# A change to a kernel

A Trainium2 kernel in raw Bass. Each change is traced through the code before it is run; then its result is given, and at the end why.

## The inputs

From the reference program:

~~~python
D_MODEL = 1024
BATCH = 1
SEQ = 256
DEPTH = 1
CHUNK = 64
Q_BLOCK = 128
MEM_LEN = 256
EPS = 1e-6
MLA_HEADS = 4
MLA_Q_RANK = 256
MLA_KV_RANK = 128
MLA_NOPE = 64
MLA_ROPE = 32
MLA_V = 128
ROPE_THETA = 10000.0
FOX_HEADS = 4
FOX_DIM = 64
CHK_HEADS = 4
CHK_DIM = 64
CHK_LEFT = 8
BAND = (CHK_LEFT + 1) * CHUNK
REL_MAX = 128
REL_SIZE = (CHUNK - 1) + REL_MAX + 1
A_WIDTH = MLA_HEADS * MLA_V
B_WIDTH = FOX_HEADS * FOX_DIM
C_WIDTH = CHK_HEADS * CHK_DIM
MIX_WIDTH = A_WIDTH + B_WIDTH + C_WIDTH
IN_SIZES = (MLA_Q_RANK, MLA_KV_RANK, MLA_ROPE,
            B_WIDTH, B_WIDTH, B_WIDTH, FOX_HEADS,
            C_WIDTH, C_WIDTH, C_WIDTH)
IN_WIDTH = sum(IN_SIZES)
IN_SPLIT_POINTS = tuple(int(v) for v in np.cumsum(IN_SIZES)[:-1])
CROSS_HEADS = 4
CROSS_DIM = 128
CROSS_WIDTH = CROSS_HEADS * CROSS_DIM
FFN_HIDDEN = ((-(-(8 * D_MODEL) // 3) + 255) // 256) * 256
DEPTH_2 = 2
N_EVEN = (DEPTH_2 + 1) // 2
N_ODD = DEPTH_2 // 2
GM_GROUPS = 4
GM_CH = D_MODEL // 8
def setup_inputs(seed=0):
    out = dict(first_inputs(seed))
    for name, value in second_inputs(seed + 1).items():
        if name != "x":
            out[name + "_2"] = value
    return out
def setup_inputs(seed=0):
    import zlib
    import numpy as np
    out = dict(_drawn_inputs(seed))
    spreads = {}
    factors = {'norm_cross': 8.0,
     'norm_mem': 6.01,
     'norm_mix_2': 5.898,
     'norm_ffn_2': 38.6,
     'ev_g_v_2': 41.723,
     'ev_b_s_2': 30.842,
     'ev_pool_scale_2': 22.169,
     'od_lam_q1_2': 64.0,
     'od_lam_k1_2': 64.0,
     'od_lam_q2_2': 131.375,
     'od_lam_k2_2': 7.397,
     'od_g_sub_2': 200.0,
     'final_norm_2': 22.5,
     'norm_ffn': 5.046}
    for name, (base, spread) in spreads.items():
        noise = np.random.default_rng([zlib.crc32(name.encode()), seed]).standard_normal(out[name].shape)
        drawn = base * np.exp(spread * noise) if base else spread * noise
        out[name] = jnp.asarray(drawn.astype(out[name].dtype))
    for name, factor in factors.items():
        out[name] = (out[name] * factor).astype(out[name].dtype)
    return out
~~~

## The kernel

This version passes the check below. Parts that the changes do not touch are left out, as marked.

~~~python
from contextlib import ExitStack
import numpy as np
import concourse.bass as bass
from concourse import mybir
P = 128
D = 1024
KT = D // P
T = 256
NB = T // P
EPS = 1e-6
NEG = -1e30
MLA_H, NOPE, ROPE, MLA_V = 4, 64, 32, 128
# ... lines 13 to 18 left out
SUB = 2.0 ** -40
SUB_MAX = 2.0 ** 26
SUM_MAX = 3.4028234663852886e38 * SUB * SUB
# ... lines 22 to 59 left out
def program(nc, d, out, probes=None, upto=99):
    ctx = ExitStack()
    with ctx:
        def sb(name, n, dt=F32):
            return ctx.enter_context(nc.sbuf_tensor(name, [P, n], dt))
        sems = {}
        def sem(name):
            if name not in sems:
                sems[name] = ctx.enter_context(nc.semaphore(name))
            return sems[name]
# ... lines 70 to 81 left out
        def col(name, i=0, n=None):
# ... lines 83 to 92 left out
        def r3(a, n):
            return a.rearrange("p (a b) -> p a b", a=n)
# ... lines 95 to 127 left out
        ffn = Region(start_reuse)
# ... lines 129 to 139 left out
        diag_2 = two.take(D)
# ... lines 141 to 151 left out
        rt3 = r3(three.take(4 * 512), 4)
# ... lines 153 to 160 left out
        diag_3 = three.take(D)
# ... lines 162 to 194 left out
        newton = sb("newton", 32)
        shared = (("HN", NB * D), ("HT", KT * T), ("ring", SLOTS * SLOT))
        with ExitStack() as whole_floats:
            hn_flat, ht_flat, ring = [whole_floats.enter_context(nc.sbuf_tensor(name, [P, n], F32))[:, :] for name, n in shared]
        hn_r, ht_r, ring_r = [sb(f"{name}_rounded", n, F32R)[:, :] for name, n in shared]
        HN = hn_flat.rearrange("p (b n) -> p b n", b=NB)
        HT = ht_flat.rearrange("p (k t) -> p k t", k=KT)
        def norm(src, dst, segs, junk=None):
            return dict(src=src, dst=dst, segs=segs, junk=junk or dst)
        whole = [(0, D)]
        NORMS = {
# ... lines 206 to 225 left out
        ss, rms, rstd = stat[:, 0:76], stat[:, 76:152], stat[:, 152:228]
        def widths(segs):
            groups = []
            for i, (lo, hi) in enumerate(segs):
                if groups and groups[-1][2] == hi - lo:
                    groups[-1][1] += 1
                else:
                    groups.append([i, i + 1, hi - lo])
            return groups
# ... lines 235 to 287 left out
        chunk_no = {name: i for i, name in enumerate(STREAM)}
# ... lines 289 to 301 left out
        def drained(ins, name):
            ins.then_inc(sem(f"drained{tile_no[name] % 8}"), 1)
# ... lines 304 to 311 left out
        act_e = r3(hn_flat[:, 0:512], 2)
        act_l = r3(hn_r[:, 0:512], 2)
        act_h = r3(hn_r[:, 512:1024], 2)
        g2_row = hn_flat[:, 1024:2048]
        hot = hn_flat.rearrange("p (u a t n) -> p u a t n", u=2, a=2, t=GROUP)
# ... lines 317 to 319 left out
        def _(pe):
# ... lines 321 to 326 left out
            def publish(ins, name):
                ins.then_inc(sem(f"filled{tile_no[name] % 8}"), 1)
                return sem(f"filled{tile_no[name] % 8}"), tile_no[name] // 8 + 1
            def rows(chunk, name, src, w, n, nk=KT):
                for b in range(NB):
                    t = claim((name, b))
                    for k in range(nk):
                        mm = pe.matmul(t[:, 0:n], src[:, k, b * P:(b + 1) * P], w[:, k, :],
                                       start=(k == 0), stop=(k == nk - 1))
                    released[chunk] = publish(mm, (name, b))
            def turned(chunk, name, src, w, n):
                for i in range(n // 256):
                    t = claim((name, i))
                    for j in range(2):
                        for k in range(KT):
                            mm = pe.matmul(t[:, j * T:(j + 1) * T], w[:, k, i * 256 + j * P:i * 256 + (j + 1) * P],
                                           src[:, k, :], start=(k == 0), stop=(k == KT - 1))
# ... lines 344 to 351 stand in the diff
                            mm = pe.transpose(t[:, (k - i) * P:(k - i + 1) * P], n["dst"](b)[:, k * P:(k + 1) * P], ident)
                        publish(mm, (norm, b, i))
            def turn_heads(name, src, width, heads):
                for b in range(NB):
                    for i in range(0, heads, 4):
                        t = claim((name, b, i))
                        for h in range(i, i + 4):
                            mm = pe.transpose(t[0:width, (h - i) * P:(h - i + 1) * P],
                                              src[:, b, h * width:(h + 1) * width], ident)
                        publish(mm, (name, b, i))
            def scores(u):
                for half in range(2):
                    t = claim(("s", u["no"], half))
                    for m in range(2):
                        pairs = u["qk"][2 * half + m]
                        for i, (q, k) in enumerate(pairs):
                            mm = pe.matmul(t[:, m * T:(m + 1) * T], q, k, start=(i == 0), stop=(i == len(pairs) - 1))
                    publish(mm, ("s", u["no"], half))
            def turn_probs(u):
                pe.wait_ge(sem("probs"), u["no"] + 1)
                for half in range(2):
                    t = claim(("pt", u["no"], half))
# ... lines 374 to 377 left out
                    publish(mm, ("pt", u["no"], half))
            def values(u):
                pe.wait_ge(sem("probs_turned"), u["no"] + 1)
                t = claim(("o", u["no"]))
# ... lines 382 to 385 left out
                publish(mm, ("o", u["no"]))
            def attention(units):
                scores(units[0])
                scores(units[1])
                for i, u in enumerate(units):
# ... lines 391 to 450 left out
            for i in range(2):
                wait_weights(pe, ("wo", i))
# ... lines 453 to 456 left out
            pe.wait_ge(sem("h_ready"), H_READY["cross"])
# ... lines 458 to 465 left out
            wait_weights(pe, ("wco",))
# ... lines 467 to 476 left out
            pe.wait_ge(sem("h_ready"), H_READY["ffn"])
# ... lines 478 to 483 left out
            down = [claim(("down", b, half)) for b in range(NB) for half in range(2)]
# ... lines 485 to 505 left out
            def experts(l):
                turn(f"peer_{l}")
                pe.wait_ge(sem("h_ready"), H_READY[f"peer_{l}"])
# ... lines 509 to 568 left out
                pe.sem_inc(sem("expert_used"), 1)
# ... lines 570 to 582 left out
            pe.wait_ge(sem("h_ready"), H_READY["mix_0"])
# ... lines 584 to 591 left out
            spread("b_s", diag_2, 4)
# ... lines 593 to 617 left out
            spread("g1_0", hn_flat)
            for i in range(2):
                wait_weights(pe, ("evo", i))
                rows(("evo", i), ("evo", i), HT, r3(weights(("evo", i)), KT), 512)
            experts(0)
            turn("mix_1")
            pe.wait_ge(sem("h_ready"), H_READY["mix_1"])
# ... lines 625 to 635 left out
            spread("g1_1", diag_3)
            for i in range(2):
                wait_weights(pe, ("odo", i))
                rows(("odo", i), ("odo", i), HT, r3(weights(("odo", i)), KT), 512)
            experts(1)
            spread("end2", diag_3)
        @block.scalar
        def _(act):
            own = [0]
            def step(ins):
                own[0] += 1
# ... lines 647 to 668 stand in the diff
                drained(ins, name)
            def stored(name):
                last = name_of_last[0]
                i = tile_no[last]
                act.wait_ge(sem(f"drained{i % 8}"), i // 8 + 1)
                act.sem_inc(sem("stored"), 1)
            name_of_last = [None]
            def put(dst, name, func=ACT.Copy, src=None):
                store(dst, name, func, src)
                name_of_last[0] = name
            def soft(u):
                k = u["no"] % 3
                act.wait_ge(sem("maxima"), u["no"] + 1)
                for m in range(4):
                    ins = act.activation(u["p"][:, m, :], u["s"][:, m, :], ACT.Exp, bias=mx[:, k, m:m + 1], accum_out=sums[:, k, m:m + 1])
                ins.then_inc(sem("probs"), 1)
            def put_probs(u):
                for half in range(2):
                    put(u["pt"][:, 2 * half:2 * half + 2].rearrange("p m a q -> p (m a q)"), ("pt", u["no"], half))
                i = tile_no[("pt", u["no"], 1)]
                act.wait_ge(sem(f"drained{i % 8}"), i // 8 + 1)
                act.sem_inc(sem("probs_turned"), 1)
            def attention(units):
                soft(units[0])
                for i, u in enumerate(units):
# ... lines 694 to 698 left out
            root("mix")
            act.wait_ge(sem("mem_loaded"), 16)
            root("mem")
            act.wait_ge(sem("consts"), 48)
            act.activation(cact[:, :], col("c"), ACT.Silu).then_inc(sem("cact"), 1)
            for b in range(NB):
                put(pa[:, b, :], (("win", 0), b), src=lambda t: t[:, 0:416])
            i = tile_no[(("win", 0), 1)]
            act.wait_ge(sem(f"drained{i % 8}"), i // 8 + 1)
            root("lat")
            for i in range(2):
                put(fqk[:, 2 * i:2 * i + 2].rearrange("p a t -> p (a t)"), (("win", 1), i))
            for b in range(NB):
                put(pc[:, b, :], (("win", 2), b), src=lambda t: t[:, 0:260])
# ... lines 713 to 715 left out
            for b in range(NB):
                put(pe_[:, b, :], (("win", 4), b), src=lambda t: t[:, 0:256])
            stored("win")
            for b in range(NB):
                put(mq[:, b, :], ("mq", b), src=lambda t: t[:, 0:384])
            for half in range(2):
                for b in range(NB):
                    put(mkv[:, b, half * 384:(half + 1) * 384], ("mkv", half, b), src=lambda t: t[:, 0:384])
# ... lines 724 to 730 left out
            for name, dst in (("mq_t", mq_t), ("mk_t", mk_t)):
                for b in range(NB):
                    put(dst[0:QK, :, b * P:(b + 1) * P], (name, b, 0), src=lambda t: r3(t[0:QK, :], 4))
                    i = tile_no[(name, b, 0)]
                    act.wait_ge(sem(f"drained{i % 8}"), i // 8 + 1)
                    act.sem_inc(sem("heads_turned"), 1)
            for b in range(NB):
                put(cross_v[:, b, :], ("cv", b))
            stored("cv")
# ... lines 740 to 747 stand in the diff
            attention(ATT["cross"])
            for b in range(NB):
                put(cross_t[:, :, b * P:(b + 1) * P], ("cross_t", b, 0), src=lambda t: r3(t, 4))
# ... lines 751 to 758 stand in the diff
                put(silu_g[:, i % 2], (("gu", i), 0), ACT.Silu)
# ... lines 760 to 774 stand in the diff
                        put(pq_t[:, s:s + 2].rearrange("p a t -> p (a t)"), (("pq", l, i), j))
                    stored(f"pq_{l}_{i}")
                    for b in range(NB):
                        put(sc[:, 4 * i:4 * i + 4, b, :], (f"sc_{l}", b, i), src=lambda t: r3(t, 4))
                    stored(f"sc_{l}_{i}")
# ... lines 780 to 791 left out
                i = tile_no[("spread", f"g2_{l}", 4)]
                act.wait_ge(sem(f"drained{i % 8}"), i // 8 + 1)
                act.sem_inc(sem("g2_row"), 1)
                with act.Fori(0, TILES // 2) as i:
# ... lines 796 to 803 stand in the diff
                put(vg[:, b, :], (("ev", 1), b), ACT.Gelu)
            stored("vg")
            for b in range(NB):
                put(pl[:, b, :], (("ev", 2), b))
            put(bs_row.rearrange("p a b -> p (a b)"), ("spread", "b_s", 0))
            stored("ev")
            for g in range(0, 4, 2):
# ... lines 811 to 813 left out
                act.sem_inc(sem("pooled"), 1)
            act.wait_ge(sem("v_var"), 1)
            act.activation(bn.rearrange("p (b n) -> p b n", b=2)[:, :, 2:3], bn.rearrange("p (b n) -> p b n", b=2)[:, :, 1:2],
                           ACT.Sqrt, bias=eps).then_inc(sem("v_root"), 1)
            for i in range(0, 8, 4):
# ... lines 819 to 826 stand in the diff
                if i in (1, 3):
                    stored(f"od{i}")
            stored("od")
            act.wait_ge(sem("angles"), 1)
# ... lines 831 to 834 left out
            for a, (name, dst) in enumerate((("dq_t", dq_t), ("dk_t", dk_t))):
                for b in range(NB):
                    for h in (0, 4):
                        put(dst[:, h:h + 4, b * P:(b + 1) * P], (name, b, h), src=lambda t: r3(t, 4))
                        i = tile_no[(name, b, h)]
                        act.wait_ge(sem(f"drained{i % 8}"), i // 8 + 1)
                        act.sem_inc(sem("heads_turned"), 1)
            attention(ATT["diff"])
            act.wait_ge(sem("y_ready"), 2)
            root("sub")
            for i in range(0, 8, 4):
# ... lines 846 to 853 stand in the diff
            def step(ins):
                own[0] += 1
                ins.then_inc(sem("dve_steps"), 1)
            def settle(but=0):
                if own[0] > but:
# ... lines 859 to 876 stand in the diff
                step(dve.tensor_tensor(sq, sq, mean, ALU.mult))
                settle()
                step(dve.tensor_scalar(sq, sq, -0.5, 1.5, ALU.mult, ALU.add))
                settle()
# ... lines 881 to 917 stand in the diff
                        drained(dve.tensor_tensor(part, part, t, ALU.add), name)
                    else:
                        tmp = hn_flat[:, (2 * b + half) * 512:(2 * b + half + 1) * 512]
# ... lines 921 to 929 stand in the diff
                    t = wait_tile(dve, ("s", u["no"], half))
                    dst = u["s"][:, 2 * half:2 * half + 2, :]
                    if u["mask"] is None:
                        ins = dve.tensor_scalar(dst, r3(t, 2), u["scale"], None, ALU.mult)
                    else:
# ... lines 935 to 938 left out
                        ins = dve.scalar_tensor_tensor(out=dst, in0=r3(t, 2), scalar=u["scale"], in1=mask, op0=ALU.mult, op1=ALU.add)
                    drained(ins, ("s", u["no"], half))
                wait_own_tile(("s", u["no"], 1))
                dve.tensor_reduce(mx[:, k, :], u["s"], AX, ALU.max, negate=True).then_inc(sem("maxima"), 1)
            def weigh(u):
                k = u["no"] % 2
                dve.wait_ge(sem("probs"), u["no"] + 1)
                step(dve.reciprocal(rinv[:, k, :], sums[:, u["no"] % 3, :]))
# ... lines 947 to 952 left out
                t = wait_tile(dve, ("o", u["no"]))
                n = 4 * u["dv"]
                if u["kind"] in ("fox", "chk"):
                    dst = u["out"].rearrange("p (a b n) -> p b a n", a=2, b=2)
                    src = t[:, 0:n].rearrange("p (b a n) -> p b a n", a=2, b=2)
                    w = w.rearrange("p (b a) -> p b a", b=2).unsqueeze(3).to_broadcast([P, 2, 2, u["dv"]])
                else:
                    dst = r3(u["out"] if u["kind"] != "diff" else dtmp[:, k, :], 4)
                    src, w = r3(t[:, 0:n], 4), bc(w, u["dv"])
                drained(dve.tensor_tensor(dst, src, w, ALU.mult), ("o", u["no"]))
                if u["kind"] == "diff":
                    wait_own_tile(("o", u["no"]))
                    pair = dtmp[:, k, :].rearrange("p (m h n) -> p h m n", h=2, m=2)
                    step(dve.tensor_tensor(r3(u["out"], 2), pair[:, :, 0, :], pair[:, :, 1, :], ALU.add))
            def attention(units):
                soft(units[0])
                soft(units[1])
                for i, u in enumerate(units):
                    if i + 2 < len(units):
                        dve.wait_ge(sem("probs"), u["no"] + 1)
                        soft(units[i + 2])
                    weigh(u)
                wait_own_tile(("o", units[-1]["no"]))
# ... lines 976 to 978 left out
            def modulation_sum():
# ... lines 980 to 987 left out
                for k in range(KT):
                    for h in range(2):
                        part, wk = acc[:, h * 256:(h + 1) * 256], w[:, k, h * 256:(h + 1) * 256]
                        if k == 0:
                            ins = dve.tensor_scalar(part, wk, cact[:, 0:1], None, ALU.mult)
                        else:
                            settle(1)
                            ins = dve.scalar_tensor_tensor(out=part, in0=wk, scalar=cact[:, k:k + 1], in1=part, op0=ALU.mult, op1=ALU.add)
                        step(ins)
                settle()
                dve.sem_inc(sem("ada_summed"), 1)
                released[name] = (sem("ada_summed"), i + 1)
            def modulation_put():
# ... lines 1001 to 1004 left out
                drained(dve.tensor_tensor(MOD[:, at_:at_ + 4], t[:, 0:4], col("ada_b", at_, 4), ALU.add), name)
# ... lines 1006 to 1017 left out
            def rotate(dst1, dst2, x1, x2, c, s, tmp):
                settle()
                for i, (x, y) in enumerate(((x1, c), (x2, s), (x1, s), (x2, c))):
                    step(dve.tensor_tensor(tmp[i], x, y, ALU.mult))
                settle()
                step(dve.tensor_tensor(dst1, tmp[0], tmp[1], ALU.subtract))
                step(dve.tensor_tensor(dst2, tmp[2], tmp[3], ALU.add))
# ... lines 1025 to 1028 left out
            scale("mix")
            gain("mix", HT, col("norm_mix"))
            dve.wait_ge(sem("masks"), 64)
            for h in range(4):
                step(dve.tensor_tensor(relb[:, :, h, :], relb[:, :, h, :], chunked, ALU.add))
            scale("mem")
            scale("lat")
            lat_g = cols[:, COLS["q_norm"][0]:COLS["q_norm"][0] + 3]
            gain("lat", lat_t, lat_g, nk=3)
            gain("mem", mem_t, col("norm_mem"))
            dve.wait_ge(sem("stored"), STORED["pc"])
            step(dve.tensor_tensor(fz[:, 0], pc[:, :, 256:260], col("f_bias").unsqueeze(1).to_broadcast([P, NB, 4]), ALU.add))
# ... lines 1041 to 1045 left out
            dve.sem_inc(sem("forget_in"), 1)
            dve.wait_ge(sem("stored"), STORED["mla"])
            for b in range(NB):
# ... lines 1049 to 1051 left out
                tmp = [r3(rtmp[:, i, :], 4) for i in range(4)]
                rotate(q[:, :, 64:80], q[:, :, 80:96], q[:, :, 64:80], q[:, :, 80:96], c, s, tmp)
# ... lines 1054 to 1056 left out
                tmp = [rtmp[:, i, 0:16] for i in range(4)]
                rotate(k[:, 0, 64:80], k[:, 0, 80:96], pa[:, b, 384:400], pa[:, b, 400:416], rot[:, b, 0:16], rot[:, b, 16:32], tmp)
# ... lines 1059 to 1062 left out
            dve.sem_inc(sem("roped"), 1)
# ... lines 1064 to 1066 left out
            for b in range(NB):
                step(dve.tensor_scalar(flb[:, b], bc(fz[:, 1, b, :], T), 8.0, None, ALU.mult))
                step(dve.tensor_scalar(nfl[:, b], bc(fz[:, 1, b, :], P), -8.0, None, ALU.mult))
            settle()
            dve.sem_inc(sem("forget"), 1)
            modulation_sum()
            attention(ATT["self"])
# ... lines 1074 to 1082 stand in the diff
            modulation_put()
            attention(ATT["cross"])
# ... lines 1085 to 1092 stand in the diff
                t = wait_tile(dve, (("gu", i), 1))
                ins = dve.tensor_tensor(act_t[:, 2 * i:2 * i + 2, :], r3(silu_g[:, i % 2], 2), r3(t, 2), ALU.mult)
                drained(ins, (("gu", i), 1))
                wait_own_tile((("gu", i), 1))
                dve.sem_inc(sem("act_ready"), 1)
                modulation_sum()
                modulation_put()
            for c in range(6):
# ... lines 1101 to 1113 stand in the diff
                        ins = dve.tensor_tensor(dst[:, b, half * 512:(half + 1) * 512], HN[:, b, half * 512:(half + 1) * 512], t, ALU.mult)
                        if b == NB - 1:
                            drained(ins, ("spread", name, 4 * half))
                        else:
# ... lines 1118 to 1127 stand in the diff
                def best_16(chains):
                    others = len(chains) - 1
                    for op in range(5):
                        for src, rest, v, at_ in chains:
                            settle(others)
                            if op == 0:
                                ins = dve.max(v[:, lo], src)
                            elif op == 1:
                                ins = dve.max_index(at_[:, lo], v[:, lo], src)
                            elif op == 2:
                                ins = dve.match_replace(rest, v[:, lo], src, 4 * NEG)
                            elif op == 3:
                                ins = dve.max(v[:, hi], rest)
                            else:
                                ins = dve.max_index(at_[:, hi], v[:, hi], rest)
                            step(ins)
                    settle()
                for i in range(4):
                    m = slice(4 * i, 4 * i + 4)
# ... lines 1147 to 1150 left out
                    step(dve.tensor_tensor(cand[:, m, 0:16], v0[:, :, 0:1].to_broadcast([P, 4, TOPK]), v1, ALU.add))
                    step(dve.tensor_tensor(cand[:, m, 16:72].rearrange("p m (i j) -> p m i j", j=8),
                                           v0[:, :, 1:8].unsqueeze(3).to_broadcast([P, 4, 7, 8]),
                                           v1[:, :, 0:8].unsqueeze(2).to_broadcast([P, 4, 7, 8]), ALU.add))
                    step(dve.tensor_tensor(cand[:, m, 72:80], v0[:, :, 8:16], v1[:, :, 0:1].to_broadcast([P, 4, 8]), ALU.add))
# ... lines 1156 to 1159 left out
                    q = slice(64 * i, 64 * i + 64)
                    p_ = fin_p[:, q]
                    row, column, whole_p = fin_f[:, 0, q], fin_f[:, 1, q], fin_f[:, 2, q]
# ... lines 1163 to 1166 left out
                    step(dve.tensor_tensor(fin_v[:, m], fin_v[:, m], bc(gsum[:, 0, m], TOPK), ALU.subtract))
# ... lines 1168 to 1170 left out
                    dve.sem_inc(sem("gate_in"), 1)
                    step(dve.tensor_scalar(row, row, -1.0, 0.0, ALU.add, ALU.max))
                    step(dve.scalar_tensor_tensor(out=column, in0=whole_p, scalar=72.0, in1=column, op0=ALU.is_lt, op1=ALU.mult))
                    settle(1)
                    step(dve.scalar_tensor_tensor(out=row, in0=whole_p, scalar=-64.0, in1=row, op0=ALU.add, op1=ALU.max))
# ... lines 1176 to 1180 left out
                    for a in range(2):
                        step(dve.tensor_tensor(r3(eq[:, a], 64), iota[:, 0:TOPK].unsqueeze(1).to_broadcast([P, 64, TOPK]),
                                               bc(fin_f[:, a, q], TOPK), ALU.is_equal))
# ... lines 1184 to 1200 left out
                dve.sem_inc(sem("chosen"), 1)
                for b in range(NB):
# ... lines 1203 to 1205 left out
                    dve.sem_inc(sem("slots"), 1)
                def one_hots(u, at_):
                    for t in range(GROUP):
                        dve.tensor_scalar(hot[:, u, 0, t, :], iota, slots_t[:, 0, bass.ds(at_ + t, 1)], None, ALU.is_equal)
                        ins = dve.tensor_scalar(hot[:, u, 1, t, :], iota, slots_t[:, 1, bass.ds(at_ + t, 1)],
                                                slots_t[:, 2, bass.ds(at_ + t, 1)], ALU.is_equal, ALU.mult)
                    ins.then_inc(sem("hot"), 1)
# ... lines 1213 to 1219 left out
                diagonal(f"g2_{l}", hn_flat, mod(l, 5))
                def high(dst, src):
                    return dve.tensor_copy(dst, src)
                def low(dst, src, h):
                    return dve.tensor_tensor(dst, src, h.bitcast(F32), ALU.subtract)
                def arrived(kind, n, turn=None):
                    s = n % E_SLOTS
                    count = 16 * (l * len(range(s, TILES, E_SLOTS)) + n // E_SLOTS + 1)
                    dve.wait_ge(sem(f"expert_{kind}{s}_arrived"), count if turn is None else turn * (16 * STEP // E_SLOTS) + count)
# ... lines 1229 to 1241 left out
                def expert(j, turn=None, more_u=True, more_v=True):
                    def at_(n, each=1):
                        return n if turn is None else turn * (STEP * each) + n
# ... lines 1245 to 1247 left out
                    g = gates[:, :, bass.ds(n, 1)].rearrange("p t o -> p (t o)") if turn is not None else gates[:, :, j]
# ... lines 1249 to 1269 left out
                    for j in range(STEP):
                        expert(j, i)
                expert(TILES - 2, more_u=False)
                split_base -= 1
                expert(TILES - 1, more_u=False, more_v=False)
                dve.wait_ge(sem("expert_used"), (l + 1) * (TILES + 1))
                for b in range(NB):
                    for half in range(2):
                        tmp = hn_flat[:, half * 512:(half + 1) * 512]
                        settle()
                        step(dve.tensor_tensor(tmp, ps[:, 2 * b + half, :], g2_row[:, half * 512:(half + 1) * 512], ALU.mult))
# ... lines 1281 to 1288 stand in the diff
            for i in range(3):
                modulation_sum()
                modulation_put()
            modulation_put()
            diagonal("b_s", diag_2, col("b_s"), 4)
# ... lines 1294 to 1305 left out
            dve.sem_inc(sem("v_var"), 1)
            dve.wait_ge(sem("v_root"), 1)
            step(dve.reciprocal(bnv[:, :, 3:4], bnv[:, :, 2:3]))
# ... lines 1309 to 1312 left out
            dve.sem_inc(sem("spatial_in"), 1)
            for g in range(0, 4, 2):
                t = wait_tile(dve, ("mixed", g))
                drained(dve.tensor_tensor(HT[:, 4 + g:6 + g, :], r3(t, 2), bc(col("pool_scale", g, 2), T), ALU.mult), ("mixed", g))
            dve.wait_ge(sem("stored"), STORED["ev"])
            for b in range(NB):
                part = HT[:, 0:4, b * P:(b + 1) * P]
                t = wait_tile(dve, ("spatial", b))
                drained(dve.tensor_tensor(part, r3(t, 4), bc(col("g_v"), P), ALU.mult), ("spatial", b))
                wait_own_tile(("spatial", b))
                step(dve.tensor_tensor(part, part, bs_row, ALU.add))
                settle()
                step(dve.tensor_tensor(part, part, ug_t[:, :, b * P:(b + 1) * P], ALU.mult))
            settle()
# ... lines 1327 to 1333 stand in the diff
            settle()
            for b in range(NB):
                step(dve.tensor_scalar(ang[:, 0, b, :], inv_f, posf[:, b:b + 1], None, ALU.mult))
            settle()
# ... lines 1338 to 1341 left out
            step(dve.tensor_scalar(ang[:, 1], ang[:, 0], float(1 / two_pi), magic, ALU.mult, ALU.add))
# ... lines 1343 to 1345 left out
            for p in (p1, p2, p3):
                step(dve.scalar_tensor_tensor(out=ang[:, 0], in0=ang[:, 1], scalar=-float(p), in1=ang[:, 0], op0=ALU.mult, op1=ALU.add))
# ... lines 1348 to 1350 left out
            step(dve.tensor_scalar(ang[:, 3], ang[:, 0], float(np.pi / 2), None, ALU.add))
# ... lines 1352 to 1354 left out
            step(dve.tensor_tensor(ang[:, 3], ang[:, 3], ang[:, 1], ALU.add))
# ... lines 1356 to 1358 left out
            dve.sem_inc(sem("angles"), 1)
# ... lines 1360 to 1362 left out
            step(dve.tensor_reduce(lam2, lam_p, AX, ALU.add))
            settle()
            dve.sem_inc(sem("lam_in"), 1)
            step(dve.memset(coef, 1.0))
            step(dve.memset(vec[:, 58:59], EPS * SUB * SUB))
            step(dve.tensor_scalar(vec[:, 56:57], col("g_sub"), 1.0 - LAM_INIT, None, ALU.mult))
            scale("mix_1")
            g = mod_gain(col("norm_mix_2", 8, 8), 1, 1)
            gain("mix_1", HT, g, mod(1, 0))
# ... lines 1372 to 1377 left out
            for a in range(2):
                dve.wait_ge(sem("stored"), STORED[f"od{2 * a + 1}"])
                for b in range(NB):
# ... lines 1381 to 1384 left out
                    rotate(y[:, :, 0:32], y[:, :, 32:64], x[:, :, 0:32], x[:, :, 32:64], c, s, [r3(rt3[:, i, :], 16) for i in range(4)])
                settle()
                dve.sem_inc(sem("roped"), 1)
# ... lines 1388 to 1390 left out
            step(dve.tensor_scalar(do, do, -SUB_MAX, None, ALU.max))
            settle()
            dve.sem_inc(sem("y_ready"), 1)
            scale("sub")
# ... lines 1395 to 1401 stand in the diff
            end_rows("end2", HN)
        @block.sync
        def _(sp):
            sp.dma_start(X.rearrange("p b n -> p (b n)"), d["x"]).then_inc(sem("x_loaded"), 16)
            sp.dma_start(cols[:, :], d["cols"]).then_inc(sem("consts"), 16)
            sp.dma_start(ident, d["perm"][:, 0:P]).then_inc(sem("consts"), 16)
            sp.dma_start(iota, d["perm"][:, P:2 * P]).then_inc(sem("consts"), 16)
            def load(i):
                name = STREAM[i]
                if i >= SLOTS:
                    s, v = released[STREAM[i - SLOTS]]
                    sp.wait_ge(s, v)
                sp.dma_start(weights(name), d["stream"][i, :, 0:SIZE.get(name, SLOT)]).then_inc(sem(f"arrived{i % SLOTS}"), 16)
            def load_experts(l):
                for j in range(SLOTS):
                    i = chunk_no[("pq", l, 3)] - j
                    s, v = released[STREAM[i]]
                    sp.wait_ge(s, v)
                base = l * TILES
                def fetch(s, src_u, src_v, scored=None, used=None):
                    if scored is not None:
                        sp.wait_ge(sem("expert_scored"), scored)
                    sp.dma_start(exp_u[:, s, :], src_u).then_inc(sem(f"expert_u{s}_arrived"), 16)
                    if used is not None:
                        sp.wait_ge(sem("expert_used"), used)
                    sp.dma_start(exp_v[:, s, :], src_v).then_inc(sem(f"expert_v{s}_arrived"), 16)
# ... lines 1428 to 1431 left out
                with sp.Fori(0, turns) as i:
# ... lines 1433 to 1438 left out
                sp.wait_ge(sem("expert_used"), (l + 1) * (TILES + 1))
            def load_keys(l):
                sp.dma_start(keys_t.rearrange("p s n -> p (s n)"), d["keys"][l]).then_inc(sem("keys_loaded"), 16)
            load(0)
            sp.dma_start(mem.rearrange("p b n -> p (b n)"), d["mem"]).then_inc(sem("mem_loaded"), 16)
            load(1)
            sp.dma_start(arena[:, 0:3 * 2 * T], d["masks"]).then_inc(sem("masks"), 16)
            sp.dma_start(rot.rearrange("p b n -> p (b n)"), d["rot"]).then_inc(sem("masks"), 16)
            sp.dma_start(relb.rearrange("p b h k -> p (b h k)"), d["rel"]).then_inc(sem("masks"), 16)
            sp.dma_start(pos_i[:, :], d["pos"]).then_inc(sem("masks"), 16)
            for i in range(2, len(STREAM)):
# ... lines 1450 to 1456 stand in the diff
                    sp.dma_start(probes[k_], src_.rearrange("p b n -> p (b n)")).then_inc(sem("dbg"), 16)
                    sp.wait_ge(sem("dbg"), 16 * [1, 2, 3, 5, 4][k_])
                if name == ("evs",):
                    sp.wait_ge(sem("x_ready"), X_READY["end1"])
                    sp.dma_start(pool_mat.rearrange("p s g t -> p (s g t)"), d["pool"]).then_inc(sem("pool_mat"), 16)
                    sp.dma_start(tri_2, d["masks"][:, 4 * T:4 * T + P]).then_inc(sem("pool_mat"), 16)
                if name == ("evs",):
                    load_keys(0)
                if name == ("od", SLOTS):
                    sp.wait_ge(sem("x_ready"), X_READY["peer_0"])
# ... lines 1467 to 1470 left out
                if name == ("pq", 0, 3):
                    sp.dma_start(causal_3.rearrange("p b k -> p (b k)"), d["masks"][:, 0:2 * T]).then_inc(sem("consts3"), 16)
                    sp.dma_start(inv_f, d["inv_f"]).then_inc(sem("consts3"), 16)
                    sp.dma_start(lam_in.rearrange("p a n -> p (a n)"), d["lam"]).then_inc(sem("consts3"), 16)
            sp.wait_ge(sem("x_ready"), X_READY["end2"])
            for b in range(NB):
# ... lines 1477 to 1483 stand in the diff
def _tiles(w):
    k, n = w.shape
    return w.reshape(k // P, P, n).transpose(1, 0, 2).reshape(P, -1)
def _layout(a):
# ... lines 1488 to 1490 left out
    w_in, ckv, gu, down = m["w_in"][0], m["w_ckv"][0], m["w_gu"][0], m["w_down"][0]
    ev, od = m["ev_w_in_2"][0], m["od_w_in_2"][0]
    for i, name in enumerate(STREAM):
        kind, j = name[0], name[1] if len(name) > 1 else 0
        c = slice(512 * j, 512 * j + 512)
# ... lines 1496 to 1503 left out
        elif kind == "wo":
# ... lines 1505 to 1507 left out
        elif kind == "wco":
# ... lines 1509 to 1511 left out
        elif kind == "down":
            t = _tiles(down[512 * j:min(512 * j + 512, FFN)])
# ... lines 1514 to 1519 left out
        elif kind == "evo":
# ... lines 1521 to 1549 left out
    for g, w in enumerate(WINDOWS):
        for t in range(T):
            lo = max(0, t + 1 - w)
# ... lines 1553 to 1580 left out
~~~

## The check

Each version is built for the chip and then run in the instruction-level simulator with its race detector on. The run must end, and the outputs must be finite and agree with the reference within bounds. A version can fail by a data race, a semaphore race, a deadlock, NaN or inf, wrong values, a read of memory that it has not written, or a refusal by the build. The simulator fills memory that was never written with NaN and refuses most reads of bytes that still belong to an earlier tile.

## Change 1, to the kernel above

~~~diff
--- before.py
+++ after.py
@@ -344,8 +344,8 @@
                     released[chunk] = publish(mm, (name, i))
             def turn(norm, nk=KT, src=None, waits=True):
                 n = NORMS[norm]
-                pe.wait_ge(sem("normed"), n["no"] + 1)
                 for b in range(NB):
+                    pe.wait_ge(sem("normed"), NB * n["no"] + b + 1)
                     for i in range(0, nk, 4):
                         t = claim((norm, b, i))
                         for k in range(i, min(i + 4, nk)):
@@ -647,22 +647,23 @@
                 ins.then_inc(sem("act_steps"), 1)
             def settle():
                 act.wait_ge(sem("act_steps"), own[0])
-            def root(name):
+            def root(name, x=None):
                 n = NORMS[name]
+                ns = len(n["segs"])
                 for b in range(NB):
+                    if x is not None:
+                        act.wait_ge(sem("x_ready"), X_READY[x] - NB + b + 1)
+                    c = n["col"] + b * ns
                     for i, (lo, hi) in enumerate(n["segs"]):
-                        c = n["col"] + b * len(n["segs"]) + i
-                        step(act.activation(n["junk"](b)[:, lo:hi], n["src"](b)[:, lo:hi], ACT.Square, accum_out=ss[:, c:c + 1]))
-                settle()
-                ns = len(n["segs"])
-                groups = widths(n["segs"])
-                for b in range(NB):
-                    for g, (i, j, width) in enumerate(groups):
-                        c = n["col"] + b * ns
+                        step(act.activation(n["junk"](b)[:, lo:hi], n["src"](b)[:, lo:hi], ACT.Square, accum_out=ss[:, c + i:c + i + 1]))
+                    settle()
+                    for i, j, width in widths(n["segs"]):
                         ins = act.activation(rms[:, c + i:c + j], ss[:, c + i:c + j], ACT.Sqrt, bias=vec[:, 58:59] if name == "sub" else eps,
                                              scale=1.0 / width)
-                        if b == NB - 1 and g == len(groups) - 1:
+                        if j == ns:
                             ins.then_inc(sem("rooted"), 1)
+                        else:
+                            step(ins)
             def store(dst, name, func=ACT.Copy, src=None):
                 t = wait_tile(act, name)
                 ins = act.activation(dst, t if src is None else src(t), func)
@@ -740,8 +741,7 @@
             attention(ATT["self"])
             act.wait_ge(sem("y_ready"), 1)
             root("y")
-            act.wait_ge(sem("x_ready"), X_READY["wo"])
-            root("cross")
+            root("cross", "wo")
             for i in range(2):
                 put(cross_q[:, 2 * i:2 * i + 2].rearrange("p a t -> p (a t)"), ("wcq", i))
             stored("wcq")
@@ -751,8 +751,7 @@
                 i = tile_no[("cross_t", b, 0)]
                 act.wait_ge(sem(f"drained{i % 8}"), i // 8 + 1)
                 act.sem_inc(sem("heads_turned"), 1)
-            act.wait_ge(sem("x_ready"), X_READY["wco"])
-            root("ffn")
+            root("ffn", "wco")
             for i in range(FT // 2):
                 if i >= 2:
                     act.wait_ge(sem("act_ready"), i - 1)
@@ -760,15 +759,13 @@
                 t = tile_no[(("gu", i), 0)]
                 act.wait_ge(sem(f"drained{t % 8}"), t // 8 + 1)
                 act.sem_inc(sem("silu"), 1)
-            act.wait_ge(sem("x_ready"), X_READY["down"])
-            root("end1")
+            root("end1", "down")
             def experts(l):
                 def gate_exp(i):
                     act.wait_ge(sem("gate_in"), 4 * l + i + 1)
                     act.activation(chosen_h[:, 2, 2 * i:2 * i + 2], fin_v[:, 4 * i:4 * i + 4].rearrange("p (h b) k -> p h b k", b=NB), ACT.Exp)\
                        .then_inc(sem("gate_exp"), 1)
-                act.wait_ge(sem("x_ready"), X_READY[f"mix_{l}"])
-                root(f"peer_{l}")
+                root(f"peer_{l}", f"mix_{l}")
                 for i in range(4):
                     for j in range(2):
                         s = 4 * i + 2 * j
@@ -796,8 +793,7 @@
                     for a in range(2):
                         act.wait_ge(sem("expert_scored"), i * 2 + (l * TILES + a + 1))
                         act.activation(act_e[:, a, :], ps[:, 4 + a, 0:T], ACT.Gelu).then_inc(sem("expert_act"), 1)
-            act.wait_ge(sem("x_ready"), X_READY["end1"])
-            root("mix_0")
+            root("mix_0", "end1")
             for i in range(2):
                 put(ug_t[:, 2 * i:2 * i + 2].rearrange("p a t -> p (a t)"), (("ev", 0), i), ACT.Gelu)
             for b in range(NB):
@@ -819,8 +815,7 @@
                 put(diag_2[:, i * P:(i + 4) * P], ("spread", "g1_0", i))
             stored("g1_0")
             experts(0)
-            act.wait_ge(sem("x_ready"), X_READY["peer_0"])
-            root("mix_1")
+            root("mix_1", "peer_0")
             for i in range(6):
                 for b in range(NB):
                     put(proj[:, b, i * 512:(i + 1) * 512], (("od", i), b))
@@ -846,8 +841,7 @@
                 put(rt3.rearrange("p a n -> p (a n)")[:, i * P:(i + 4) * P], ("spread", "g1_1", i))
             stored("g1_1")
             experts(1)
-            act.wait_ge(sem("x_ready"), X_READY["peer_1"])
-            root("end2")
+            root("end2", "peer_1")
         @block.vector
         def _(dve):
             own = [0]
@@ -859,18 +853,17 @@
                     dve.wait_ge(sem("dve_steps"), own[0] - but)
             def bc(a, n):
                 return a.unsqueeze(2).to_broadcast([a.shape[0], a.shape[1], n])
-            def scale(name):
+            def scale_block(name, b):
                 n = NORMS[name]
-                dve.wait_ge(sem("rooted"), n["no"] + 1)
-                a, b_ = n["col"], n["col"] + 2 * len(n["segs"])
-                r = rstd[:, a:b_]
-                step(dve.reciprocal(r, rms[:, a:b_]))
-                mean, sq = newton[:, 0:b_ - a], newton[:, 16:16 + b_ - a]
+                ns = len(n["segs"])
+                dve.wait_ge(sem("rooted"), NB * n["no"] + b + 1)
+                c = slice(n["col"] + b * ns, n["col"] + (b + 1) * ns)
+                r = rstd[:, c]
+                step(dve.reciprocal(r, rms[:, c]))
+                mean, sq = newton[:, 16 * b:16 * b + ns], newton[:, 16 * b + 8:16 * b + 8 + ns]
                 e = EPS * SUB * SUB if name == "sub" else EPS
-                ns = len(n["segs"])
-                for b in range(NB):
-                    for i, j, width in widths(n["segs"]):
-                        step(dve.tensor_scalar(mean[:, b * ns + i:b * ns + j], ss[:, a + b * ns + i:a + b * ns + j], 1.0 / width, e, ALU.mult, ALU.add))
+                for i, j, width in widths(n["segs"]):
+                    step(dve.tensor_scalar(mean[:, i:j], ss[:, c][:, i:j], 1.0 / width, e, ALU.mult, ALU.add))
                 settle()
                 step(dve.tensor_tensor(sq, r, r, ALU.mult))
                 settle()
@@ -881,37 +874,41 @@
                 step(dve.tensor_tensor(r, r, sq, ALU.mult))
                 settle()
                 if name == "sub":
-                    step(dve.scalar_tensor_tensor(out=rstd[:, a:b_], in0=ss[:, a:b_], scalar=SUM_MAX, in1=rstd[:, a:b_], op0=ALU.is_le, op1=ALU.mult))
+                    step(dve.scalar_tensor_tensor(out=r, in0=ss[:, c], scalar=SUM_MAX, in1=r, op0=ALU.is_le, op1=ALU.mult))
                     settle()
-                for b in range(NB):
-                    for i, (lo, hi) in enumerate(n["segs"]):
-                        c = n["col"] + b * len(n["segs"]) + i
-                        ins = dve.tensor_scalar(n["dst"](b)[:, lo:hi], n["src"](b)[:, lo:hi], rstd[:, c:c + 1], None, ALU.mult)
-                        if b == NB - 1 and i == len(n["segs"]) - 1:
-                            ins.then_inc(sem("normed"), 1)
-                        else:
-                            step(ins)
+                for i, (lo, hi) in enumerate(n["segs"]):
+                    ins = dve.tensor_scalar(n["dst"](b)[:, lo:hi], n["src"](b)[:, lo:hi], r[:, i:i + 1], None, ALU.mult)
+                    if i == ns - 1:
+                        ins.then_inc(sem("normed"), 1)
+                    else:
+                        step(ins)
+            def scale(name, blocks=range(NB)):
+                for b in blocks:
+                    scale_block(name, b)
             def gain(name, dst, g, shift=None, nk=KT):
                 ins = None
                 for b in range(NB):
                     for i in range(0, nk, 4):
                         j = min(i + 4, nk)
                         t = wait_tile(dve, (name, b, i))
-                        part = dst[:, i:j, b * P:(b + 1) * P]
-                        ins = dve.tensor_tensor(part, r3(t[:, 0:(j - i) * P], j - i), bc(g[:, i:j], P), ALU.mult)
+                        if shift is None:
+                            part = dst[:, i:j, b * P:(b + 1) * P]
+                            ins = dve.tensor_tensor(part, r3(t[:, 0:(j - i) * P], j - i), bc(g[:, i:j], P), ALU.mult)
+                        else:
+                            for k in range(i, j):
+                                ins = dve.tensor_scalar(dst[:, k, b * P:(b + 1) * P], t[:, (k - i) * P:(k - i + 1) * P], g[:, k:k + 1],
+                                                        shift[:, k:k + 1], ALU.mult, ALU.add)
+                                if k < j - 1:
+                                    step(ins)
                         drained(ins, (name, b, i))
                 wait_own_tile((name, b, i))
-                if shift is not None:
-                    for b in range(NB):
-                        part = dst[:, :, b * P:(b + 1) * P]
-                        step(dve.tensor_tensor(part, part, bc(shift, P), ALU.add))
-                    settle()
+                settle()
                 dve.sem_inc(sem("h_ready"), 1)
             def wait_own_tile(name):
                 i = tile_no[name]
                 dve.wait_ge(sem(f"drained{i % 8}"), i // 8 + 1)
-            def add_to_x(tiles, row=None):
-                for (b, half), name in tiles:
+            def add_to_x(tiles, row=None, norm=None):
+                for n, ((b, half), name) in enumerate(tiles):
                     t = wait_tile(dve, name)
                     part = X[:, b, half * 512:(half + 1) * 512]
                     if row is None:
@@ -921,9 +918,13 @@
                         drained(dve.tensor_tensor(tmp, t, row[:, half * 512:(half + 1) * 512], ALU.mult), name)
                         wait_own_tile(name)
                         step(dve.tensor_tensor(part, part, tmp, ALU.add))
-                wait_own_tile(name)
-                settle()
-                dve.sem_inc(sem("x_ready"), 1)
+                    if half == 1:
+                        for tile_ in range(n + 1):
+                            wait_own_tile(tiles[tile_][1])
+                        settle()
+                        dve.sem_inc(sem("x_ready"), 1)
+                        if b == 0:
+                            scale_block(norm, 0)
             def soft(u):
                 k = u["no"] % 3
                 for half in range(2):
@@ -1074,9 +1075,9 @@
             dve.sem_inc(sem("y_ready"), 1)
             scale("y")
             gain("y", HT, col("out_norm"))
-            add_to_x([((b, i), (("wo", i), b)) for i in range(2) for b in range(NB)])
+            add_to_x([((b, i), (("wo", i), b)) for i in range(2) for b in range(NB)], norm="cross")
             modulation_put()
-            scale("cross")
+            scale("cross", [1])
             modulation_sum()
             gain("cross", HT, col("norm_cross"))
             modulation_sum()
@@ -1085,8 +1086,8 @@
             dve.sem_inc(sem("cross_out"), 1)
             modulation_sum()
             modulation_put()
-            add_to_x([((b, half), ("wco", b, half)) for b in range(NB) for half in range(2)])
-            scale("ffn")
+            add_to_x([((b, half), ("wco", b, half)) for b in range(NB) for half in range(2)], norm="ffn")
+            scale("ffn", [1])
             gain("ffn", HT, col("norm_ffn"))
             for i in range(FT // 2):
                 dve.wait_ge(sem("silu"), i + 1)
@@ -1101,13 +1102,13 @@
                 modulation_sum()
                 if c < 4:
                     modulation_put()
-            add_to_x([((b, half), ("down", b, half)) for b in range(NB) for half in range(2)])
+            add_to_x([((b, half), ("down", b, half)) for b in range(NB) for half in range(2)], norm="end1")
             for _ in range(2):
                 modulation_put()
             diagonal("end1", diag_f, col("final_norm"))
-            scale("end1")
+            scale("end1", [1])
             def end_rows(name, dst):
-                dve.wait_ge(sem("normed"), NORMS[name]["no"] + 1)
+                dve.wait_ge(sem("normed"), NB * NORMS[name]["no"] + NB)
                 for half in range(2):
                     t = wait_tile(dve, ("spread", name, 4 * half))
                     for b in range(NB):
@@ -1118,10 +1119,10 @@
                             step(ins)
                 settle()
                 wait_own_tile(("spread", name, 4))
-                dve.sem_inc(sem("x_ready"), 1)
+                dve.sem_inc(sem("x_ready"), NB)
             end_rows("end1", X)
             def experts(l):
-                scale(f"peer_{l}")
+                scale(f"peer_{l}", [1])
                 g = mod_gain(col("norm_ffn_2", 8 * l, 8), l, 4)
                 gain(f"peer_{l}", HT, g, mod(l, 3))
                 lo, hi = slice(0, 8), slice(8, 16)
@@ -1281,8 +1282,8 @@
                         settle()
                         part = X[:, b, half * 512:(half + 1) * 512]
                         step(dve.tensor_tensor(part, part, tmp, ALU.add))
-                settle()
-                dve.sem_inc(sem("x_ready"), 1)
+                    settle()
+                    dve.sem_inc(sem("x_ready"), 1)
             scale("mix_0")
             g = mod_gain(col("norm_mix_2", 0, 8), 0, 1)
             gain("mix_0", HT, g, mod(0, 0))
@@ -1327,7 +1328,7 @@
             dve.sem_inc(sem("h_ready"), 1)
             diagonal("g1_0", hn_flat, mod(0, 2))
             dve.wait_ge(sem("stored"), STORED["g1_0"])
-            add_to_x([((b, i), (("evo", i), b)) for i in range(2) for b in range(NB)], diag_2)
+            add_to_x([((b, i), (("evo", i), b)) for i in range(2) for b in range(NB)], diag_2, "peer_0")
             experts(0)
             dve.wait_ge(sem("consts3"), 48)
             step(dve.tensor_copy(posf, pos_i[:, :]))
@@ -1395,7 +1396,8 @@
             gain("sub", HT, vec[:, 56:57].to_broadcast([P, 8]))
             diagonal("g1_1", diag_3, mod(1, 2))
             dve.wait_ge(sem("stored"), STORED["g1_1"])
-            add_to_x([((b, i), (("odo", i), b)) for i in range(2) for b in range(NB)], rt3.rearrange("p a n -> p (a n)"))
+            add_to_x([((b, i), (("odo", i), b)) for i in range(2) for b in range(NB)],
+                     rt3.rearrange("p a n -> p (a n)"), "peer_1")
             experts(1)
             diagonal("end2", diag_3, col("final_norm_2"))
             scale("end2")
@@ -1450,7 +1452,7 @@
                 name = STREAM[i]
                 if probes and name in (("evs",), ("pq", 0, 0), ("od", 0), ("odo", 0), ("pq", 1, 0)):
                     k_ = {("evs",): 0, ("pq", 0, 0): 1, ("od", 0): 2, ("pq", 1, 0): 3, ("odo", 0): 4}[name]
-                    sp.wait_ge(sem("x_ready"), [4, 5, 6, 7, 6][k_])
+                    sp.wait_ge(sem("x_ready"), [8, 10, 12, 14, 12][k_])
                     if k_ == 4:
                         sp.wait_ge(sem("y_ready"), 2)
                     src_ = do if k_ == 4 else X
@@ -1477,7 +1479,7 @@
                 sp.dma_start(out[0, b * P:(b + 1) * P, :], HN[:, b, :]).then_inc(sem("written"), 16)
             sp.wait_ge(sem("written"), 16 * NB)
 H_READY = {n: i + 1 for i, n in enumerate(("mix", "lat", "mem", "y", "cross", "ffn", "mix_0", "even_y", "peer_0", "mix_1", "sub", "peer_1"))}
-X_READY = {n: i + 1 for i, n in enumerate(("wo", "wco", "down", "end1", "mix_0", "peer_0", "mix_1", "peer_1", "end2"))}
+X_READY = {n: NB * (i + 1) for i, n in enumerate(("wo", "wco", "down", "end1", "mix_0", "peer_0", "mix_1", "peer_1", "end2"))}
 STORED = {n: i + 1 for i, n in enumerate(("pc", "win", "mla", "cv", "wcq", "vg", "ev", "g1_0", *(f"{n}_0_{i}" for i in range(4) for n in ("pq", "sc")),
                                           "od1", "od3", "od", "g1_1", *(f"{n}_1_{i}" for i in range(4) for n in ("pq", "sc"))))}
 SPREADS = {n: i for i, n in enumerate(("end1", "b_s", "g1_0", "g2_0", "g1_1", "g2_1", "end2"))}
~~~

### Trace

1. Hunks in order.
- `turn`: the wait on `normed` moves into the block loop, with threshold `NB*no+b+1`.
- `root`: takes `x`, waits on `x_ready` per block, settles per block and increments `rooted` per block. It writes `junk(b)`, `ss` and `rms`.
- Act call sites: each outer `x_ready` wait is folded into `root(name, x)`.
- `scale` becomes `scale_block`, using `newton`, `rstd`, `normed` and `rooted` per block.
- `gain`: a shifted gain becomes one `tensor_scalar` per k from PSUM into `dst`.
- `add_to_x`: increments `x_ready` per block and calls `scale_block(norm, 0)` inside.
- DVE call sites: `scale(..., [1])` after the adds. `end_rows` waits for `NB*no+NB` and adds NB to `x_ready`.
- Expert tail: `settle()` and the `x_ready` increment move inside `for b`.
- Probes and `X_READY`: counts doubled.

2. `normed` and `rooted` counts. A norm numbered `no` has increments 2·no+1 and 2·no+2. For cross, block 0 comes inside `add_to_x` and block 1 in `scale("cross", [1])`; only `modulation_put` stands between, and its printed lines touch neither semaphore. Act runs root y, then root cross, so its order matches. `if j == ns` fires once per block, on the last width group. `if i == ns - 1` fires once per block on DVE. The `end_rows` threshold 2·no+2 is the second block. The counts agree.

3. `x_ready` counts. `X_READY` is wo 2, wco 4, down 6, end1 8, mix_0 10, peer_0 12, mix_1 14, peer_1 16, end2 18. Each `add_to_x` gives two increments, `end_rows` adds two at once, and the expert tail gives two. For wo, act waits 2−2+0+1 = 1, then 2. For root mix_0 it waits 7, then 8; the jump from 6 to 8 meets both. For root mix_1 it waits 11, then 12. Probe values 8, 10, 12, 14, 12 are twice 4, 5, 6, 7, 6. All `x_ready` increments printed are DVE's, in program order.

4. Deadlock inside `add_to_x`? Wo tile order is (0,0), (1,0), (0,1), (1,1). At n=2, b=0 and half=1, DVE waits for tiles 0 to 2, increments `x_ready` to 1, and enters `scale_block("cross", 0)`, which waits on `rooted`. Act is past root y and needs only `x_ready >= 1`, so it raises `rooted`. DVE then takes tile (1,1), whose matmul reads HT and needs nothing from cross. For wco and down, block 0 ends at n=1, with the same handshake. For evo, act is past `stored("g1_0")`, which DVE has already waited for. No cycle appears.

5. Newton arithmetic by block. `newton` has 32 columns: block 0 takes 0.. and 8.., block 1 takes 16.. and 24... The largest printed width is eight segments, if sub is by head: 24+8 = 32 fits. The old form `newton[:, 16:16 + 2*ns]` in 32 columns also bounds ns at 8. `r` and `mean` are written before a settle, and each later step has a settle. The statistic columns `n["col"] + b*ns` cover the old range. `ss` is complete before `rms`, because act settles between the Square and the Sqrt. This closes.

6. Shifted `gain`. The new operand is `t[:, (k-i)*P:...]`, one PSUM tensor, with `g[:, k:k+1]` and `shift[:, k:k+1]` as [P,1] scalars. The Trainium skill's VectorE page allows two pointer scalars of one dtype, and its PSUM page limits tensor inputs from PSUM to one, not counting pointer scalars. Both conditions hold if both are float32, as modulation columns. For k = 0..3 the first three ops step and the fourth is `drained`; the final `wait_own_tile` and `settle()` precede `h_ready`. Closed.

7. Row case of `add_to_x`: does act's junk meet DVE's temporary? `tmp = hn_flat[:, (2*b+half)*512 : ...]`. Block 0 uses columns 0–1023, block 1 uses 1024–2047. For evo, after the block 0 increment only columns 1024–2047 are still written as tmp. If `junk(0)` is HN block 0 it is columns 0–1023, so they are disjoint. The `spread("g1_0", hn_flat)` read ended before `stored("g1_0")`. Closed.

8. Expert tail, where the temporary is different. The lines are:
`for b in range(NB): for half in range(2): tmp = hn_flat[:, half * 512:(half + 1) * 512]`.
The index has no b. Trips: b=0, half 0 writes columns 0–511; b=0, half 1 writes 512–1023; then `settle()` and `x_ready` becomes 11. Next b=1, half 0 writes 0–511 again from `ps` and `g2_row`, and adds tmp into X block 1; half 1 does the same with 512–1023. Only then does `x_ready` become 12.

9. What does act do at 11? `root("mix_1", "peer_0")` waits for `x_ready` 12−2+0+1 = 11 and issues `act.activation(n["junk"](0)[:, lo:hi], n["src"](0)[:, lo:hi], ACT.Square, ...)`. By `junk=junk or dst`, a norm without its own junk writes its dst. If that dst is `HN[:, 0, :]`, then by `HN = hn_flat.rearrange("p (b n) -> p b n", b=NB)` the bytes are columns 0–1023, exactly tmp. The NORMS entries are left out, so for mix_1 this is not printed; a rounded `hn_r` view would cover the same bytes, since its buffers reuse the freed space of the float ones.

10. Is any norm's dst fixed by printed lines? `end_rows("end2", HN)` multiplies `HN[:, b, ...]` by the row after waiting for end2's `normed`, so end2's dst is HN. `root("end2", "peer_1")` waits for 15 at block 0, and the tail of `experts(1)` then has block 1's tmp still to write at columns 0–1023. The default junk there is HN block 0.

11. Does another wait order them? Act's own earlier waits are on `expert_scored`, from before the tail. DVE's `settle` in b=1 waits only on `dve_steps`. Nothing on DVE waits for act between the increment to 11 and the tmp write. The Trainium skill's overview says engines run in parallel and synchronize only through semaphores. Act's Square write and DVE's tmp write and read are thus unordered. Previously the single increment followed both blocks, which ordered them.

12. Other bytes there: `g2_row` is columns 1024–2047, read in b=1; act's block 1 junk waits for 12, after the settle. X blocks are disjoint. Only tmp collides.

13. Weighing. Counts, handshakes, operands and the Newton columns close. The unguarded place is the expert tail: block 0's early increment frees act to write HN block 0 while DVE reuses those columns for block 1. It rests on the hidden junk for mix_1 or end2 being the default. If act overwrites tmp between its write and its read, values are wrong as well, but the race detector would report the overlap first. The forecast is a data race on hn_flat columns 0–1023.

Verdict before the run: it fails with a data race (chance of passing: 12 in 100).

### Result

The version failed with a data race.

~~~text
RaceCondition: Single-core race (core 0)
WRITE(HN) without proper synchronization with prior op WRITE(HN) which is Activation instruction #363, but this WRITE is only synchronized with Activation instructions through #362.
Prior Instruction I-4214 : ACT Activation wait:S[x_ready]>=11 out=[dt.float32@HN_set:[[2048, 128], [1, 1024]], dt.float32@stat_set+24:[[240, 128], [1, 1]]] in=[dt.float32@X_set:[[2048, 128], [1, 1024]], 0, 1, 0] func=ActivationFunctionType.Square  update:S[act_steps]++1
Current Instruction I-7193 : DVE TensorTensor wait:S[dve_steps]>=950 out=[dt.float32@HN_set:[[2048, 128], [1, 512]]] in=[dt.float32@ps_set+1024:[[4096, 128], [1, 512]], dt.float32@HN_set+1024:[[2048, 128], [1, 512]]] op=AluOpType.mult  update:S[dve_steps]++1
~~~

## Trying a fix

Steps 8 to 11 found this. I-4214 is act's block 0 Square, wait `x_ready>=11`, on HN columns 0-1023; I-7193 is the tail's product for b=1, half 0 (`ps_set+1024`), writing 0-511. Block 1 needs other scratch: `g2_row`'s half, in its last use. `add_to_x` already indexes by b.

~~~diff
--- before.py
+++ after.py
@@ -1277,5 +1277,5 @@
                 for b in range(NB):
                     for half in range(2):
-                        tmp = hn_flat[:, half * 512:(half + 1) * 512]
+                        tmp = hn_flat[:, (2 * b + half) * 512:(2 * b + half + 1) * 512]
                         settle()
                         step(dve.tensor_tensor(tmp, ps[:, 2 * b + half, :], g2_row[:, half * 512:(half + 1) * 512], ALU.mult))
~~~

Block 1 now writes only columns 1024-2047, which act's Square for block 1 touches after `x_ready` reaches 12. Each product overwrites exactly the half of `g2_row` it reads, element for element, and block 0's reads are settled before. No count or space changes, and both calls of `experts` share the line. The risk is a left-out reader of `g2_row`, or a later fault around peer_1 or end2 that the first stop hid; both look small. Chance of passing: 87 in 100.

The patched version passed the check.

The run confirms that the patched version passes in the simulator; it was not run on a chip. The patch cures the fault: it adds no wait and keeps the early release. It gives up only the contents of `g2_row`, overwritten by block 1. The forecast's "after `x_ready` reaches 12" holds for mix_1; for end2 the threshold is 16. The printed code shows no other place to mend.

## Why change 1 failed

The deciding rule is in the code and the overview page of the Trainium skill: engines are ordered only by semaphores. Before the change, one increment followed both blocks and act waited for it, which protected the shared columns. A chip could be harmed: squares landing between the write and read of `tmp` would enter X (not run).

The trace in hindsight. The forecast was right. Steps 8, 9 and 11 decided it: the b-less index, the threshold 11 and the absence of a wait.

Step 7 overstates one range: "only columns 1024–2047 are still written as tmp". By the tile order (0,0), (1,0), (0,1), (1,1), only (1,1) remains, at (2*1+1)*512 = 1536, so columns 1536–2047. Its disjointness conclusion stands.

Step 9 rested on the left-out NORMS entry of mix_1; the message settles it, a Square writing float32 HN. Step 10's default junk for end2 remains an inference. Step 6 assumed float32 scalars, and the race stopped the run too early to settle later code; the patched version keeps that gain and ran to the end.

To carry over. When a completion increment is split from whole-result to per-block, check each buffer that later blocks still read or write against every conflicting read or write the early release lets another engine start, junk outputs included.
